# A change to a kernel

A Trainium2 kernel in raw Bass. Each change is traced through the code before it is run; then its result is given, and at the end why.

## The inputs

From the reference program:

~~~python
D_MODEL = 1024
BATCH = 1
SEQ = 512
DEPTH = 2
MIX_WIDTH = D_MODEL
GDN_HEADS = 4
GDN_DK = D_MODEL // 8
GDN_DV = D_MODEL // 8
GDN_CONV = 4
GDN_CHUNK = 64
GDN_QK = GDN_HEADS * GDN_DK
GDN_V = GDN_HEADS * GDN_DV
SC_WIDTH = D_MODEL // 4
SC_CONV = 3
DIFF_HEADS = 4
DIFF_DV = D_MODEL // 16
DIFF_DQK = DIFF_DV // 2
DIFF_QK = DIFF_HEADS * 2 * DIFF_DQK
DIFF_V = DIFF_HEADS * DIFF_DV
ATTN_BLOCK = 128
REL_BUCKETS = 32
REL_MAX_DIST = 128
PEER_HEADS = 8
PEER_KEYS = 128
PEER_EXPERTS = PEER_KEYS * PEER_KEYS
PEER_TOPK = 16
PEER_DKEY = D_MODEL // 4
PEER_BLOCK = 128
EPS = 1e-6
IN_SPLITS = (GDN_QK, GDN_QK, GDN_V, GDN_V, GDN_HEADS, GDN_HEADS,
             SC_WIDTH, SC_WIDTH, SC_WIDTH,
             DIFF_QK, DIFF_QK, DIFF_V)
IN_WIDTH = 2 * GDN_QK + 2 * GDN_V + 2 * GDN_HEADS + 3 * SC_WIDTH + 2 * DIFF_QK + DIFF_V
kernel_name = 'hybrid_gdn_shortconv_diffattn_peer'
_drawn_inputs = setup_inputs
def setup_inputs(seed: int = 0) -> dict:
    key = jax.random.key(seed)
    ks = jax.random.split(key, 20)
    f32 = jnp.float32
    def nrm(k, shape, scale):
        return jax.random.normal(k, shape, f32) * scale
    dt = jnp.exp(jax.random.uniform(ks[6], (DEPTH, GDN_HEADS), f32, math.log(1e-3), math.log(1e-1)))
    return {
        'x': nrm(ks[0], (BATCH, SEQ, D_MODEL), 1.0),
        'rel_bias': nrm(ks[1], (REL_BUCKETS, DIFF_HEADS), 0.5),
        'attn_norm': 1.0 + nrm(ks[2], (DEPTH, D_MODEL), 0.02),
        'w_in': nrm(ks[3], (DEPTH, D_MODEL, IN_WIDTH), D_MODEL ** -0.5),
        'gdn_conv': nrm(ks[4], (DEPTH, GDN_CONV, 2 * GDN_QK + GDN_V), GDN_CONV ** -0.5),
        'gdn_a_log': jnp.log(jax.random.uniform(ks[5], (DEPTH, GDN_HEADS), f32, 1.0, 16.0)),
        'gdn_dt_bias': dt + jnp.log(-jnp.expm1(-dt)),
        'gdn_out_norm': 1.0 + nrm(ks[7], (DEPTH, GDN_DV), 0.02),
        'sc_conv': nrm(ks[8], (DEPTH, SC_CONV, SC_WIDTH), SC_CONV ** -0.5),
        'diff_q_norm': 1.0 + nrm(ks[9], (DEPTH, DIFF_DQK), 0.02),
        'diff_k_norm': 1.0 + nrm(ks[10], (DEPTH, DIFF_DQK), 0.02),
        'diff_lambda': nrm(ks[11], (DEPTH, 4, DIFF_DQK), 0.1),
        'diff_subln': 1.0 + nrm(ks[12], (DEPTH, DIFF_DV), 0.02),
        'w_out': nrm(ks[13], (DEPTH, MIX_WIDTH, D_MODEL), MIX_WIDTH ** -0.5),
        'ffn_norm': 1.0 + nrm(ks[14], (DEPTH, D_MODEL), 0.02),
        'peer_wq': nrm(ks[15], (DEPTH, D_MODEL, PEER_HEADS * PEER_DKEY), D_MODEL ** -0.5),
        'peer_keys': nrm(ks[16], (DEPTH, PEER_HEADS, 2, PEER_KEYS, PEER_DKEY // 2), (PEER_DKEY // 2) ** -0.5),
        'peer_u': nrm(ks[17], (DEPTH, PEER_EXPERTS, D_MODEL), D_MODEL ** -0.5),
        'peer_v': nrm(ks[18], (DEPTH, PEER_EXPERTS, D_MODEL), 0.25),
    }
def setup_inputs(seed=0):
    import zlib
    import numpy as np
    out = dict(_drawn_inputs(seed))
    spreads = {}
    factors = {'gdn_out_norm': 3.085, 'diff_q_norm': 3.234, 'diff_k_norm': 3.213, 'diff_subln': 3.407}
    for name, (base, spread) in spreads.items():
        noise = np.random.default_rng([zlib.crc32(name.encode()), seed]).standard_normal(out[name].shape)
        drawn = base * np.exp(spread * noise) if base else spread * noise
        out[name] = jnp.asarray(drawn.astype(out[name].dtype))
    for name, factor in factors.items():
        out[name] = (out[name] * factor).astype(out[name].dtype)
    return out
~~~

## The kernel

This version passes the check below. Parts that the changes do not touch are left out, as marked.

~~~python
import math
from contextlib import ExitStack
import concourse.bass as bass
import numpy as np
from concourse import mybir
P = 128
D = 1024
SEQ = 512
DEPTH = 2
TILES = SEQ // P
PAIRS = DEPTH * TILES
KC = D // P
EPS = 1e-6
GH = 4
TAPS = 4
SC_TAPS = 3
IN_W = 3592
C_Z, C_B, C_A, C_SC, C_DQ, C_DV = 1536, 2048, 2052, 2056, 2824, 3336
BLK = IN_W // 8
BUCKETS = 32
MASK_ROW = BUCKETS
ROWS_OH = 64
MASKED = -1e30
GW = 1024
STRIP = 896
EXPERTS = 16384
TOPK = 16
PH = 8
K = PH * TOPK
UNIT = 4
HALF = K // 2
NV = HALF // UNIT
EARLY = 4
SLOTS = 16
LEVELS = 7
WSLOTS = 4
W_ITEMS = 28
PG, PA, P_CW, P_SW, P_ON, P_QG, P_SUB, P_NA, P_DT, P_LAM, P_OFF = 0, 1024, 1032, 1080, 1086, 1214, 1278, 1342, 1346, 1350, 1351
P_W = 1352
PROJ = {"solo": (["nT0", "nT1"] + [f"pj{b}" for b in range(4)], [f"pj{b}" for b in range(4, 8)]),
        "lead": (["nT0", "nT1", "kT0", "kT1"] + [f"{n}{b}" for b in range(4) for n in ("pj", "pk")], [f"{n}{b}" for b in range(4, 8) for n in ("pj", "pk")]),
        "follow": ([], [])}
MIXERS = (["sT0", "sT1", "gcum", "grow"]
# ... lines 44 to 48 left out
SELECT = "sc:G r0:V r1:V r2:CV r3:V r5:V r9:V r11:V r13:V r15:V r17:V r20:V r21:V"
PLAN = {
# ... lines 51 to 60 left out
def sequence(plan, first=False):
    out, row, n = [], 0, dict.fromkeys("ULHGCS", 0)
    n["V"] = EARLY
    for part in plan.split():
        where, kinds = part.split(":")
        for kind in kinds:
            if not (first and kind == "V" and n["V"] < NV):
                out.append((where, kind, n[kind], row))
                row += {"U": 1, "V": UNIT}.get(kind, 0)
            n[kind] += 1
    assert n["U"] == K and n["V"] in (2 * NV + EARLY, 3 * NV) and [n[k] for k in "LHGCS"] == [1, 1, 2, 2, 1] and row % SLOTS == 0
    return out
def rows_of(seq):
    return [(kind, n) for _, kind, n, _ in seq for _ in range({"U": 1, "V": UNIT}.get(kind, 0))]
ORDER = {**{m: sequence(PLAN[m]) for m in PLAN}, "first": sequence(PLAN["first"], True), "solo": []}
LAST = rows_of(ORDER["first"])[-SLOTS:]
assert all(rows_of(ORDER[m])[-SLOTS:] == LAST for m in ("lead", "follow"))
QUARTER = P // UNIT
WBUFS = 4
AHEAD = 2
BANKS = 4
TAIL_PRODUCTS = {**{f"op{b}": 16 + 2 * b for b in range(2)}, **{f"wq{b}": 20 + 2 * b for b in range(4)}}
PRODUCTS = {"solo": {**{f"pj{b}": 2 * b for b in range(8)}, **TAIL_PRODUCTS, **{f"pk{b}": W_ITEMS + 2 * b for b in range(8)}}, "lead": {**{f"pk{b}": 2 * b for b in range(8)}, **TAIL_PRODUCTS},
            "follow": TAIL_PRODUCTS}
FIRST_ITEM = {"solo": 0, "lead": 0, "follow": 16}
BANK, FULL = {}, {}
for _mode, (_a, _b) in PROJ.items():
    _g = _a + ["xT0", "xT1", "xT2"] + _b + MIXERS + (["kT0", "kT1"] + [f"pk{b}" for b in range(8)] if _mode == "solo" else [])
    BANK[_mode] = {n: (i % BANKS, i // BANKS + 1) for i, n in enumerate(_g)}
    FULL[_mode] = {n: sum(i % BANKS == k % BANKS and m not in PRODUCTS[_mode] for k, m in enumerate(_g[:i + 1])) for i, n in enumerate(_g)}
def build(nc, x, rel_bias, attn_norm, w_in, gdn_conv, gdn_a_log, gdn_dt_bias, gdn_out_norm, sc_conv, diff_q_norm,
# ... lines 92 to 94 left out
    ALU = mybir.AluOpType
    ACT = mybir.ActivationFunctionType
    AX = mybir.AxisListType.X
    ctx = ExitStack()
    with ctx:
        def sb(name, cols, dt=f32):
            return ctx.enter_context(nc.sbuf_tensor(name, [P, cols], dt))
        def sem(name):
            return ctx.enter_context(nc.semaphore(name))
# ... lines 104 to 110 left out
        proj, projB = sb("proj", IN_W), sb("projB", IN_W)
        par = sb("par", P_W)
# ... lines 113 to 122 left out
        hist = sb("hist", 12 * 3)
# ... lines 124 to 129 left out
        ar = sb("arena", 5672)
        work = [ctx.enter_context(nc.psum_tensor(f"work{b}", [P, 512], f32)) for b in range(BANKS)]
        accs = ctx.enter_context(nc.psum_tensor("accs", [P, D], f32))
        n2U = ctx.enter_context(nc.psum_tensor("n2U", [P, D], f32))
        acc = [accs[:, 512 * c:512 * c + 512] for c in range(2)]
        idle = acc + [n2U[:, 512 * c:512 * c + 512] for c in range(2)]
        step_names = ["var_ready", "sd_ready", "h_copied", "ssq_ready",
                      "conv_in", "conv_done", "silu_done", "gate_arg", "gate_exp", "gate_ln", "g_ready", "gc_ready",
                      "eg_ready", "et_arg", "et_ready", "qk_scaled", "kb_ready", "qg_ready", "kd_ready", "mx_ready", "TT_ready",
                      "at_ready", "wT_negated", "state_ready", "z_silu", "y_ready", "ysc_ready", "dqk_ready", "kv_stored", "window_ready",
                      "lg_ready", "exp_ready", "attn_ready", "yd_ready",
                      "acc_read", "gb_sig"]
        late_names = ["dve_chain", "normed", "par_loaded", "keys_loaded", "gates_arg", "gates_exp", "gelu_ready", "gated", "coef_ready"]
        cur = [0]
        class Turn:
            def __init__(self, sets, always=()):
                self.sets, self.always = sets, always
            def __getitem__(self, key):
                return self.always[key] if key in self.always else self.sets[cur[0]][key]
        S = Turn([{n: sem(f"{n}_{p}") for n in late_names} for p in range(2)], {n: sem(n) for n in step_names})
        full = Turn([[sem(f"bank_full{b}_{p}") for b in range(BANKS)] for p in range(2)])
        free = Turn([[sem(f"bank_free{b}_{p}") for b in range(BANKS)] for p in range(2)])
        TURN = {"solo": 0, "lead": 0, "follow": 1, None: 0}
        def turn(a, first):
            cur[0] = 1 if first else TURN[a]
        def stale():
            p = 1 - cur[0]
            return list(S.always.values()) + list(S.sets[p].values()) + full.sets[p] + free.sets[p]
# ... lines 158 to 163 left out
        pro_load, pro_bias, pro_misc, pro_pool, pro_dve, pro_pe, pro_scr, pro_done = (sem(n) for n in (
            "pro_load", "pro_bias", "pro_misc", "pro_pool", "pro_dve", "pro_pe", "pro_scr", "pro_done"))
        pro_key, pro_keyT, pro_act, pro_exp, pro_lam = (sem(n) for n in ("pro_key", "pro_keyT", "pro_act", "pro_exp", "pro_lam"))
        pro_strip, pro_gain, pro_taps, pro_rest = sem("pro_strip"), sem("pro_gain"), sem("pro_taps"), sem("pro_rest")
        pro_chain, met, pro_ffn = sem("pro_chain"), sem("steps_met"), sem("pro_ffn")
        def v3(ap, b, c):
            return ap.rearrange("p (b c) -> p b c", b=b, c=c)
        def rep(ap, axis, n):
            s = list(ap.shape)
            return ap.unsqueeze(axis).to_broadcast(s[:axis] + [n] + s[axis:])
        def layer(j):
            return j // TILES
        def cut(ap, size, i):
            return ap[:, bass.ds(i * size, size)]
        conv_x, conv_y, sT, xs, tapv = ar[:, 0:1572], ar[:, 1572:3108], ar[:, 3108:3876], ar[:, 3876:4136], ar[:, 4136:5672]
        sq, kb, qhT, khT, kbT, qgT = ar[:, 0:1024], ar[:, 1024:1536], ar[:, 1536:2048], ar[:, 2048:2560], ar[:, 2560:3072], ar[:, 3072:3584]
# ... lines 180 to 182 left out
        gbc, nwT, vnew, osb = proj[:, 0:512], kbT, xm, mxa
        qn, kn, vb = proj[:, 0:512], proj[:, 512:1024], proj[:, 1024:1536]
        nTk = ar[:, 3108:4132]
        win, lgs, aTs, qTa, dsq = ar[:, 0:2048], ar[:, 2048:4096], ar[:, 4096:5120], n2A[:, 0:256], n2A[:, 256:768]
        od, odsq = proj[:, 0:256], proj[:, 256:512]
# ... lines 188 to 203 left out
        def wslot(i, n):
            s = (i % WSLOTS) * 2048
            return wring[:, s:s + 4 * n].rearrange("p (k n) -> p k n", k=4)
        def schedule(eng, step):
            step(0, "solo", False)
            step(1, "follow", True, True)
            with eng.Fori(2, PAIRS - 1, 2) as t:
                step(t, "lead", True)
                step(t + 1, "follow", True)
            step(PAIRS, None, True)
        def items_before(t, mode):
            if mode == "solo":
                return W_ITEMS * t
            both = 2 * W_ITEMS - FIRST_ITEM["follow"]
            return both // 2 * (t - int(mode == "follow")) + (2 * W_ITEMS - both) + (W_ITEMS if mode == "follow" else 0)
        mode = ["solo"]
        def raw():
            return projB if mode[0] == "follow" else proj
        def par_of(l):
            return (par[:], par1)[l]
        def order(a, first):
            return ORDER["first" if first else a]
        def units_v(t, q):
            return 2 * NV * (t - 1) + q - NV
        def halves(ap, c):
            return ap[:, HALF * c:HALF * c + HALF].rearrange("p (j q) -> p q j", q=UNIT)
        def quarter(i):
            return slice(QUARTER * i, QUARTER * i + QUARTER)
        def columns(c, o):
            return slice(HALF * c + NV * o, HALF * c + NV * o + NV)
        def row_count(t, row, first):
            return 16 * (row // SLOTS + 1 + (0 if first else 2 * K // SLOTS * (t - 1) - UNIT * (NV - EARLY) // SLOTS))
        def unit_of(q):
            return (q - NV) % (2 * NV)
        block = ctx.enter_context(nc.Block())
        @block.sync
        def _(sp):
            h3, x3 = hbuf[:].rearrange("p (t d) -> p t d", t=TILES), x[0].rearrange("(t p) d -> p t d", p=P)
            sp.dma_start(h3[:, 0:1], x3[:, 0:1]).then_inc(pro_load, 16)
            sp.dma_start(par[:, PA:PA + KC], attn_norm[0].rearrange("(k p) -> p k", p=P), allow_slow_non_contiguous=True).then_inc(pro_gain, 16)
            sp.dma_start(bucket_of[0:ROWS_OH], bucket_onehot).then_inc(pro_bias, 16)
            sp.dma_start(bias_of[0:BUCKETS], rel_bias).then_inc(pro_bias, 16)
# ... lines 246 to 259 left out
            def weights(j, mode, first=False):
                for i in range(FIRST_ITEM[mode], W_ITEMS + (16 if mode == "solo" else 0)):
                    if first and i == 16:
                        sp.dma_start(v3(keys_in, 32, P), peer_keys.rearrange("l h p n d -> n (l h p) d")).then_inc(pro_key, 16)
                        sp.dma_start(h3[:, 1:TILES], x3[:, 1:TILES]).then_inc(pro_rest, 16)
                    if first and i == 20:
                        tables()
# ... lines 267 to 288 left out
        def _(pool):
            n = [0]
            def link(ins):
                n[0] += 1
                ins.then_inc(pro_pool, 1)
                pool.wait_ge(pro_pool, n[0])
# ... lines 295 to 338 left out
            def gather(table, idx, row):
                s = row % SLOTS
                nc.gpsimd.indirect_dma_start(ring[:, s * D:(s + 1) * D], None, table, bass.IndirectOffsetOnAxis(ap=idx, axis=0)).then_inc(row_in[s], 16)
            def step(t, a, gathered, first=False):
                if not gathered:
# ... lines 344 to 362 left out
        def _(act):
            now = [0]
            def filled(name):
                b, o = BANK[mode[0]][name]
                if name in PRODUCTS[mode[0]]:
                    act.wait_ge(w_used, items_before(now[0], mode[0]) + PRODUCTS[mode[0]][name] - FIRST_ITEM[mode[0]] + 2)
                else:
                    act.wait_ge(full[b], FULL[mode[0]][name])
                return work[b]
            def empty(name, dst, cols, scale=None, src=None):
                w = filled(name)
                s = w[:, 0:cols] if src is None else src(w)
                kw = {} if scale is None else {"scale": scale}
                nc.scalar.activation(dst, s, ACT.Copy, **kw).then_inc(free[BANK[mode[0]][name][0]], 1)
            def got(name, dst):
                empty(name, dst, 512)
            def got_normed(name, dst, i):
                w = filled(name)
                for k in range(4):
                    ins = nc.scalar.activation(dst[:, P * k:P * k + P], w[:, P * k:P * k + P], ACT.Copy, scale=par[:, PA + 4 * i + k:PA + 4 * i + k + 1])
                ins.then_inc(free[BANK[mode[0]][name][0]], 1)
            roots = [0]
            def root(n):
                roots[0] += 1
                act.wait_ge(S["var_ready"], roots[0])
                nc.scalar.activation(sd[:, 0:n], var[:, 0:n], ACT.Sqrt).then_inc(S["sd_ready"], 1)
            def coef_blocks(t, first, q):
                if not (first and q < NV + WBUFS):
                    act.wait_ge(usedV, units_v(t, q + 1 - WBUFS))
                if q % NV == 0:
                    act.wait_ge(S["coef_ready"], q // NV)
                for r in range(UNIT):
                    d, kk = UNIT * (q % WBUFS) + r, UNIT * unit_of(q) + r
                    nc.scalar.activation(wv[:, d * QUARTER:(d + 1) * QUARTER], stack[:], ACT.Copy, scale=coefR[:, kk:kk + 1]).then_inc(blocks_ready, 1)
            def blocks_to(t, first, q):
                for i in range(q if q % NV == 0 else q + AHEAD, min(q + AHEAD, q // NV * NV + NV - 1) + 1):
                    coef_blocks(t, first, i)
            def stage_a(j, mix, u, first):
# ... lines 401 to 404 left out
                if not follow:
                    act.wait_ge(S["h_copied"], 1)
                    nc.scalar.activation(proj[:, 1024:2048], proj[:, 0:1024], ACT.Square, accum_out=ssq[:, 0:1]).then_inc(S["ssq_ready"], 1)
                    root(1)
                mix("n1")
                if lead:
                    act.wait_ge(S["h_copied"], 2)
                    nc.scalar.activation(proj[:, 2048:3072], n2A[:], ACT.Square, accum_out=ssq[:, 0:1]).then_inc(S["ssq_ready"], 1)
                    root(1)
                if not follow:
# ... lines 415 to 419 left out
                def proj_out(b):
                    mix(f"pj{b}")
                    if follow:
                        return
                    empty(f"pj{b}", proj[:, b * BLK:(b + 1) * BLK], BLK)
                    if lead:
                        empty(f"pk{b}", projB[:, b * BLK:(b + 1) * BLK], BLK)
                for b in range(4):
                    proj_out(b)
                for i in range(3):
                    empty(f"xT{i}", v3(conv_x, 12, 131)[:, 4 * i:4 * i + 4, 3:131], 512, src=lambda w: v3(w[:], 4, P))
                mix("xT")
                proj_out(4)
                act.wait_ge(S["gate_arg"], 1)
                nc.scalar.activation(beta, raw()[:, C_B:C_B + 4], ACT.Sigmoid).then_inc(S["gb_sig"], 1)
                nc.scalar.activation(ga1, ga1, ACT.Exp).then_inc(S["gate_exp"], 1)
                proj_out(5)
                act.wait_ge(S["gate_arg"], 2)
                nc.scalar.activation(ga2, ga1, ACT.Ln).then_inc(S["gate_ln"], 1)
                proj_out(6)
                act.wait_ge(S["conv_done"], 1)
                nc.scalar.activation(conv_y, conv_y, ACT.Silu).then_inc(S["silu_done"], 1)
                nc.scalar.activation(raw()[:, C_Z:C_Z + 512], raw()[:, C_Z:C_Z + 512], ACT.Silu).then_inc(S["z_silu"], 1)
                proj_out(7)
                got("sT0", sT[:, 0:512])
                empty("sT1", sT[:, 512:768], 256)
# ... lines 446 to 449 left out
                nc.scalar.activation(egl, gl, ACT.Exp).then_inc(S["eg_ready"], 1)
                nc.scalar.activation(ed, gdif, ACT.Exp).then_inc(S["eg_ready"], 1)
                act.wait_ge(S["et_arg"], 1)
                nc.scalar.activation(et, et, ACT.Exp).then_inc(S["et_ready"], 1)
                for i in range(3):
                    got(f"cN{i}", proj[:, 512 * i:512 * i + 512])
                mix("cN")
                root(8)
                mix("kbT")
                got("qhT", qhT)
                got("khT", khT)
                got("kbT", kbT)
                got("qgT", qgT)
                mix("X0")
                for m in range(1, LEVELS):
                    mix(f"L{m}")
                    if m == 3:
                        root(16)
                    if m == LEVELS - 1:
                        w = filled("dT")
                        jj = j % TILES
                        nc.scalar.activation(qTa, w[:, 0:256], ACT.Copy)
                        kdst = v3(keyT[:], 2, SEQ)[:, :, bass.ds(jj * P, P)]
                        nc.scalar.activation(kdst, v3(w[:, 256:512], 2, P), ACT.Copy).then_inc(free[BANK[mode[0]]["dT"][0]], 1)
                        nc.scalar.activation(vcache[:, bass.ds(jj * 256, 256)], raw()[:, C_DV:C_DV + 256], ACT.Copy).then_inc(S["kv_stored"], 1)
                    got(f"X{m}", xm)
                mix("wT")
                empty("wT", nwT, 512, scale=-1.0)
                got("vn", vnew)
                mix("vn")
                got("oo", osb)
                root(4)
                mix("sn")
                if not u:
                    act.wait_ge(pro_strip, 64)
                for h in range(4):
                    o = h * STRIP + 384
                    jj = j % TILES
                    nc.scalar.activation(win[:, 512 * h:512 * h + 512], strip[:, bass.ds(o - 128 * jj, 512)], ACT.Copy).then_inc(S["window_ready"], 1)
                got("yT", nT[:, 0:512])
                mix("y")
                for h in range(4):
# ... lines 492 to 496 left out
                    if h:
                        mix(f"at{h}")
                        got(f"aT{h-1}", aTs[:, 512 * ((h - 1) % 2):512 * ((h - 1) % 2) + 512])
                        empty(f"pv{h-1}", od[:, 64 * (h - 1):64 * h], 64, scale=lrec[:, 2 * h - 2:2 * h - 1])
                got("aT3", aTs[:, 512:1024])
                empty("pv3", od[:, 192:256], 64, scale=lrec[:, 6:7])
                mix("pv3")
                root(4)
                empty("zT", nT[:, 768:1024], 256)
                mix("op0")
                mix("op1")
                act.wait_ge(S["lg_ready"], 8)
                if not u:
                    act.wait_ge(pro_scr, 16 * 7)
                act.dma_start(keysT, keys_scr[bass.ds(layer(j), 1)].rearrange("o p n -> p (o n)")).then_inc(S["keys_loaded"], 16)
                mix("nm")
                act.wait_ge(S["h_copied"], {"solo": 2, "lead": 3, "follow": 1}[mode[0]])
                nc.scalar.activation(junk, n2A[:], ACT.Square, accum_out=ssq[:, 0:1]).then_inc(S["ssq_ready"], 1)
                root(1)
                for i in range(2):
                    got(f"mT{i}", nT[:, 512 * i:512 * i + 512])
                if solo:
                    act.wait_ge(pro_rest, 16)
                    nc.scalar.activation(projB[:, 0:D], hbuf[:, D:2 * D], ACT.Square, accum_out=ssq[:, 0:1]).then_inc(S["ssq_ready"], 1)
                    root(1)
                    act.wait_ge(S["normed"], 3)
# ... lines 523 to 532 left out
                def second_out(blocks):
                    for b in blocks:
                        if solo:
                            empty(f"pk{b}", projB[:, b * BLK:(b + 1) * BLK], BLK)
# ... lines 537 to 539 left out
                if follow and not first:
                    act.wait_ge(S["normed"], 1)
                    act.dma_start(par[:], par_scr[1:2].rearrange("o p n -> p (o n)")).then_inc(S["par_loaded"], 16)
                for c in range(2):
                    for i in range(8):
# ... lines 545 to 552 left out
            def by_quarter(dst, src, c):
                for q in range(UNIT):
                    for o in range(UNIT):
                        ins = nc.scalar.activation(halves(dst, c)[quarter(o), q, :], src[quarter(q), columns(c, o)], ACT.Copy)
                return ins
            def row_numbers(t, first, c):
                if c and not first:
                    act.wait_ge(usedV, units_v(t, NV))
                act.wait_ge(idx_ready, 2 * t - 1 + c)
                by_quarter(idxR[:], idxU, c).then_inc(idxR_ready, 1)
            def coefs(c):
                act.wait_ge(S["gated"], c + 1)
                by_quarter(coefR[:], hid, c).then_inc(S["coef_ready"], 1)
            def gelu(t, c):
                act.wait_ge(usedU, K * (t - 1) + HALF * (c + 1))
                h = hid[:, HALF * c:HALF * c + HALF]
                nc.scalar.activation(h, h, ACT.Gelu).then_inc(S["gelu_ready"], 1)
            def finish(t, a, first):
                if a == "follow" and not first:
                    act.wait_ge(S["par_loaded"], 16)
                act.drain().then_inc(act_end, 1)
                act.wait_ge(step_go, t + 1)
                act.sem_inc(met, 1)
            def exps():
                act.wait_ge(pro_misc, 16 * 17)
                for l in range(DEPTH):
                    na = par_of(l)[:, P_NA:P_NA + 4]
                    nc.scalar.activation(na, na, ACT.Exp).then_inc(pro_exp, 1)
                act.wait_ge(pro_lam, 1)
                nc.scalar.activation(small[:, 0:4], small[:, 0:4], ACT.Exp).then_inc(pro_exp, 1)
            def strips_out():
                for i in range(8):
                    act.wait_ge(pro_pe, i + 1)
                    nc.scalar.activation(keys_out[:, 512 * i:512 * i + 512], idle[i % 4], ACT.Copy).then_inc(pro_act, 1)
            def keys_back(i0):
                act.wait_ge(pro_strip, 64)
                for i in range(i0, i0 + 4):
                    act.wait_ge(pro_pe, 9 + i)
                    nc.scalar.activation(keys_out[:, 512 * i:512 * i + 512], idle[i % 4], ACT.Copy).then_inc(pro_keyT, 1)
            def prepare(name):
                if name == "pj2":
                    exps()
                if name == "conv":
                    strips_out()
                if name in ("at1", "at2"):
                    keys_back(4 * int(name[2]) - 4)
# ... lines 599 to 604 left out
                def mix(name):
                    if not gathered:
                        prepare(name)
                    for where, kind, n, _ in order(a, first):
                        if gathered and where == name and kind == "V":
                            blocks_to(t, first, n)
                        if gathered and where == name and kind == "G":
                            gelu(t, n)
                        if gathered and where == name and kind in "LH":
                            row_numbers(t, first, "LH".index(kind))
                        if gathered and where == name and kind == "C":
                            coefs(n)
# ... lines 617 to 623 left out
        def _(pe):
            def fill(name):
                b, o = BANK[mode[0]][name]
                if o > 1:
                    pe.wait_ge(free[b], o - 1)
                return work[b]
            def filled(name, ins):
                ins.then_inc(full[BANK[mode[0]][name][0]], 1)
            def out_of(name):
                b, o = BANK[mode[0]][name]
                pe.wait_ge(free[b], o)
            def flip(name, blocks, cols=P):
                w = fill(name)
                for i, s in enumerate(blocks):
                    ins = nc.tensor.transpose(w[:, i * P:(i + 1) * P], s, ident[:])
                filled(name, ins)
            def blocks(ap, n):
                return [ap[:, i * P:(i + 1) * P] for i in range(n)]
            def heads(name, pairs):
                w = fill(name)
                for i, (l, r) in enumerate(pairs):
                    ins = nc.tensor.matmul(w[:, i * P:(i + 1) * P], l, r, start=True, stop=True)
                filled(name, ins)
            def rows_v(t, first, q, row):
                if q == NV and not first:
                    pe.wait_ge(S["acc_read"], 1)
                pe.wait_ge(blocks_ready, UNIT * units_v(t, q + 1))
                for r in range(UNIT):
                    pe.wait_ge(row_in[(row + r) % SLOTS], row_count(t, row + r, first))
                for c in range(2):
                    for r in range(UNIT):
                        d, s = UNIT * (q % WBUFS) + r, (row + r) % SLOTS
                        ins = nc.tensor.matmul(acc[c][quarter(r), :], wv[:, d * QUARTER:(d + 1) * QUARTER], ring[:, s * D + 512 * c:s * D + 512 * c + 512],
                                               start=(unit_of(q) == 0), stop=(unit_of(q) == 2 * NV - 1))
                ins.then_inc(usedV, 1)
# ... lines 659 to 671 left out
            def stage_a(j, mix):
# ... lines 673 to 769 left out
                def logits(h):
                    for m in range(2):
                        name = f"lg{h}{m}"
                        w = fill(name)
                        b, o = h // 2, 32 * (2 * (h % 2) + m)
                        filled(name, nc.tensor.matmul(w[:], qTa[o:o + 32, b * P:(b + 1) * P], keyT[o:o + 32, b * SEQ:(b + 1) * SEQ], start=True, stop=True))
                def turned(h):
                    pe.wait_ge(S["attn_ready"], h + 1)
                    lg = lgs[:, (h % 2) * 1024:(h % 2) * 1024 + 512]
                    flip(f"aT{h}", blocks(lg, 4))
                def values(h):
                    out_of(f"aT{h}")
                    w = fill(f"pv{h}")
                    for kt in range(TILES):
                        ins = nc.tensor.matmul(w[:, 0:64], aTs[:, 512 * (h % 2) + kt * P:512 * (h % 2) + (kt + 1) * P],
                                               vcache[:, kt * 256 + 64 * h:kt * 256 + 64 * h + 64], start=(kt == 0), stop=(kt == 3))
                    filled(f"pv{h}", ins)
# ... lines 787 to 807 left out
                mix("nm")
                pe.wait_ge(S["normed"], {"solo": 2, "lead": 3, "follow": 1}[mode[0]])
                for i in range(2):
                    flip(f"mT{i}", blocks(n2A[:, 512 * i:512 * i + 512], 4))
# ... lines 812 to 835 left out
            def tap_columns():
                pe.wait_ge(pro_misc, 16 * 17)
                for b in range(12):
                    nc.tensor.transpose(accs[:, b * 8:(b + 1) * 8], taps[0:8, b * P:(b + 1) * P], ident[0:8, 0:8])
                for b in range(2):
                    ins = nc.tensor.transpose(accs[:, 128 + b * 8:134 + b * 8], sctaps[0:6, b * P:(b + 1) * P], ident[0:6, 0:6])
                ins.then_inc(pro_taps, 1)
            def bias_strips():
                pe.wait_ge(pro_dve, 1)
                pe.wait_ge(pro_done, 1)
                for h in range(4):
                    for q in range(2):
                        i = 2 * h + q
                        if i >= 4:
                            pe.wait_ge(pro_act, i - 3)
                        nc.tensor.matmul(idle[i % 4], bias_wide[0:ROWS_OH, h * P:(h + 1) * P], bucket_of[0:ROWS_OH, 512 * q:512 * q + 512],
                                         start=True, stop=True).then_inc(pro_pe, 1)
            def key_columns(i0):
                pe.wait_ge(pro_key, 16)
                for i in range(i0, i0 + 4):
                    pe.wait_ge(pro_act, min(8, i + 5))
                    if i >= 4:
                        pe.wait_ge(pro_keyT, i - 3)
                    for a in range(4):
                        b = 4 * i + a
                        ins = nc.tensor.transpose(idle[i % 4][:, a * P:(a + 1) * P], keys_in[:, b * P:(b + 1) * P], ident[:])
                    ins.then_inc(pro_pe, 1)
            def prepare(name):
                if name == "pj2":
                    tap_columns()
                if name == "conv":
                    bias_strips()
                if name in ("at1", "at2"):
                    key_columns(4 * int(name[2]) - 4)
# ... lines 870 to 876 left out
                def mix(name):
                    if not gathered:
                        prepare(name)
                    for where, kind, n, row in order(a, first):
                        if gathered and where == name and kind == "V":
                            rows_v(t, first, n, row)
# ... lines 883 to 891 left out
        def _(dve):
            count = {}
            V = nc.vector
            def link(ins, signal="dve_chain"):
                if isinstance(signal, str):
                    count[signal] = count.get(signal, 0) + 1
                    signal = (S[signal], count[signal])
                ins.then_inc(signal[0], 1)
                dve.wait_ge(*signal)
            def filled(name, j=None):
                b, o = BANK[mode[0]][name]
                if name in PRODUCTS[mode[0]]:
                    dve.wait_ge(w_used, items_before(j, mode[0]) + PRODUCTS[mode[0]][name] - FIRST_ITEM[mode[0]] + 2)
                else:
                    dve.wait_ge(full[b], FULL[mode[0]][name])
                return work[b], (free[b], o)
            def emptied(name):
                b, o = BANK[mode[0]][name]
                dve.wait_ge(free[b], o)
            roots = [0]
            def root(n, width):
                V.tensor_scalar(var[:, 0:n], ssq[:, 0:n], 1.0 / width, EPS, ALU.mult, ALU.add).then_inc(S["var_ready"], 1)
                roots[0] += 1
                dve.wait_ge(S["sd_ready"], roots[0])
                link(V.reciprocal(rstd[:, 0:n], sd[:, 0:n]))
            def squares(tmp, ap, n, w):
                link(V.tensor_tensor(tmp, ap, ap, ALU.mult))
                link(V.tensor_reduce(ssq[:, 0:n], v3(tmp, n, w), AX, ALU.add))
            def dot(t, first, kk, row):
                s = row % SLOTS
                dve.wait_ge(row_in[s], row_count(t, row, first))
                rw = ring[:, s * D:(s + 1) * D]
                V.tensor_tensor_reduce(out=rw, in0=rw, in1=n2U[:], scale=1.0, scalar=0.0, op0=ALU.mult, op1=ALU.add,
                                       accum_out=hid[:, kk:kk + 1]).then_inc(usedU, 1)
            def top16(n, w, src, vals, inds, mix, r):
# ... lines 927 to 943 left out
            def stage_a(j, mix, u, first):
                jj = j % TILES
                lead, follow = mode[0] == "lead", mode[0] == "follow"
                if not follow:
                    link(V.tensor_copy(proj[:, 0:1024], cut(hbuf, D, jj)), "h_copied")
                mix("n0")
                V.tensor_copy(ccur, cut(carry, 1, j))
                V.tensor_copy(coff, par[:, P_OFF:P_OFF + 1])
                x3, y3, t3 = v3(conv_x, 12, 131), v3(conv_y, 12, P), v3(tapv, 12, P)
                link(V.tensor_copy(x3[:, :, 0:3], v3(hist[:], 12, 3)))
                if not follow:
                    dve.wait_ge(S["ssq_ready"], 1)
                    root(1, D)
                    V.tensor_scalar(proj[:, 0:1024], proj[:, 0:1024], rstd[:, 0:1], None, ALU.mult).then_inc(S["normed"], 1)
                if lead:
                    link(V.tensor_copy(n2A[:], cut(hbuf, D, (j + 1) % TILES)), "h_copied")
# ... lines 960 to 963 left out
                for b in range(4):
                    mix(f"pj{b}")
                for i in range(3):
                    emptied(f"xT{i}")
                cw = v3(par[:, P_CW:P_CW + 48], 12, TAPS)
                def tap(t):
                    link(V.tensor_tensor(t3, x3[:, :, t:t + P], rep(cw[:, :, t], 2, P), ALU.mult))
                    link(V.tensor_tensor(y3, y3, t3, ALU.add), "conv_done" if t == TAPS - 1 else "dve_chain")
                link(V.tensor_tensor(y3, x3[:, :, 0:P], rep(cw[:, :, 0], 2, P), ALU.mult))
                tap(1)
                mix("xT")
                mix("pj4")
                if not follow:
                    emptied("pj4")
                link(V.tensor_tensor(xa, raw()[:, C_A:C_A + 4], par[:, P_DT:P_DT + 4], ALU.add))
                link(V.tensor_scalar(ga1, xa, -1.0, None, ALU.mult))
                link(V.tensor_tensor(ga1, ga1, xa, ALU.min), "gate_arg")
                tap(2)
                mix("pj5")
                dve.wait_ge(S["gate_exp"], 1)
# ... lines 984 to 1007 left out
                w, fr = filled("grow")
                link(V.tensor_tensor(v3(et, 4, P), v3(w[:], 4, P), rep(gc, 2, P), ALU.subtract), fr)
                link(V.tensor_scalar(et, et, 0.0, None, ALU.min), "et_arg")
                mix("cN")
                emptied("cN0")
                emptied("cN1")
                qk = proj[:, 0:1024]
                squares(sq, qk, 8, P)
                root(8, 1.0)
                link(V.tensor_scalar(rstd[:, 0:4], rstd[:, 0:4], P ** -0.5, None, ALU.mult))
                link(V.tensor_tensor(v3(qk, 8, P), v3(qk, 8, P), rep(rstd[:, 0:8], 2, P), ALU.mult), "qk_scaled")
                dve.wait_ge(S["gb_sig"], 1)
                link(V.tensor_tensor(v3(kb, 4, P), v3(kn, 4, P), rep(beta, 2, P), ALU.mult), "kb_ready")
                emptied("cN2")
                link(V.tensor_tensor(v3(vb, 4, P), v3(vb, 4, P), rep(beta, 2, P), ALU.mult))
                mix("kbT")
                dve.wait_ge(S["eg_ready"], 3)
# ... lines 1025 to 1035 left out
                def level(m):
                    link(V.scalar_tensor_tensor(out=v3((mxa, mxb)[m % 2], 4, P), in0=rep(depth[:], 1, 4), scalar=m + 1.0, in1=v3(lt, 4, P),
                                                op0=ALU.is_equal, op1=ALU.mult), "mx_ready")
# ... lines 1039 to 1043 left out
                filled("qgT")
                link(V.tensor_tensor(v3(ttm, 4, P), rep(ident[:], 1, 4), v3(mxa, 4, P), ALU.subtract), "TT_ready")
                dqk = raw()[:, C_DQ:C_DQ + 512]
                for m in range(1, LEVELS):
                    if m + 1 < LEVELS:
                        level(m + 1)
                    mix(f"L{m}")
                    if m == 2:
                        squares(dsq, dqk, 16, 32)
                    if m == 3:
                        root(16, 32)
                        link(V.tensor_tensor(v3(dqk, 16, 32), v3(dqk, 16, 32), rep(rstd[:, 0:16], 2, 32), ALU.mult))
                        d4 = dqk.rearrange("p (a b c) -> p a b c", a=2, b=8)
                        link(V.tensor_tensor(d4, d4, rep(v3(par[:, P_QG:P_QG + 64], 2, 32), 2, 8), ALU.mult), "dqk_ready")
                    if m < LEVELS - 1:
                        w, fr = filled(f"D{m}")
# ... lines 1060 to 1064 left out
                w, fr = filled("sn")
                link(V.tensor_tensor(v3(state[:], 4, P), v3(state[:], 4, P), rep(egl, 2, P), ALU.mult))
                link(V.tensor_tensor(state[:], state[:], w[:], ALU.add), fr)
                link(V.tensor_scalar(state[:], state[:], ccur, None, ALU.mult))
                mix("sn")
                emptied("oo")
                squares(dsq, osb, 4, P)
                root(4, P)
                link(V.tensor_tensor(v3(osb, 4, P), v3(osb, 4, P), rep(rstd[:, 0:4], 2, P), ALU.mult))
                link(V.tensor_tensor(v3(osb, 4, P), v3(osb, 4, P), rep(par[:, P_ON:P_ON + P], 1, 4), ALU.mult))
                dve.wait_ge(S["z_silu"], 1)
                link(V.tensor_tensor(osb, osb, raw()[:, C_Z:C_Z + 512], ALU.mult), "y_ready")
                mix("y")
                def logits(h):
                    dve.wait_ge(S["window_ready"], 4)
                    if h >= 2:
                        filled(f"aT{h-2}")
                    for m in range(2):
                        w, fr = filled(f"lg{h}{m}")
                        i = 2 * h + m
                        o = ((h % 2) * 2 + m) * 512
                        link(V.tensor_tensor_reduce(out=lgs[:, o:o + 512], in0=w[:], in1=win[:, 512 * h:512 * h + 512], scale=1.0, scalar=-3e38,
                                                    op0=ALU.add, op1=ALU.max, accum_out=lmax[:, i:i + 1]), fr)
                        link(V.tensor_scalar(lneg[:, i:i + 1], lmax[:, i:i + 1], -1.0, None, ALU.mult), "lg_ready")
                def attend(h):
                    dve.wait_ge(S["exp_ready"], 2 * h + 2)
                    o = (h % 2) * 1024
                    link(V.reciprocal(lrec[:, 2 * h:2 * h + 2], lsum[:, 2 * h:2 * h + 2]))
                    link(V.tensor_scalar(lcoef[:, h:h + 1], lrec[:, 2 * h + 1:2 * h + 2], par[:, P_LAM:P_LAM + 1], lsum[:, 2 * h:2 * h + 1], ALU.mult, ALU.mult))
                    link(V.scalar_tensor_tensor(out=lgs[:, o:o + 512], in0=lgs[:, o + 512:o + 1024], scalar=lcoef[:, h:h + 1], in1=lgs[:, o:o + 512],
                                                op0=ALU.mult, op1=ALU.add), "attn_ready")
# ... lines 1096 to 1098 left out
                    mix(f"at{h}")
                    attend(h - 1)
                attend(3)
                mix("pv3")
                for h in range(4):
                    emptied(f"pv{h}")
                squares(odsq, od, 4, 64)
                root(4, 64)
                link(V.tensor_tensor(v3(od, 4, 64), v3(od, 4, 64), rep(rstd[:, 0:4], 2, 64), ALU.mult))
                link(V.tensor_tensor(v3(od, 4, 64), v3(od, 4, 64), rep(par[:, P_SUB:P_SUB + 64], 1, 4), ALU.mult), "yd_ready")
                for i in range(2):
                    mix(f"op{i}")
                    w, fr = filled(f"op{i}", j)
# ... lines 1112 to 1114 left out
                mix("nm")
                dve.wait_ge(S["ssq_ready"], {"solo": 2, "lead": 3, "follow": 1}[mode[0]])
                root(1, D)
                link(V.scalar_tensor_tensor(out=n2A[:], in0=n2A[:], scalar=rstd[:, 0:1], in1=par[:, PG:PG + D],
# ... lines 1119 to 1128 left out
            def select(c, mix):
                def part(ap, n):
                    return ap[:, n * c:n * c + n]
                o, hc = 11 * c, slice(PH // 2 * c, PH // 2 * c + PH // 2)
# ... lines 1133 to 1160 left out
                link(V.scalar_tensor_tensor(out=ea, in0=ea, scalar=float(P), in1=eb, op0=ALU.mult, op1=ALU.add))
                V.tensor_scalar(part(idxU[:], HALF), ea, coff, None, ALU.add).then_inc(idx_ready, 1)
                dve.wait_ge(S["gates_exp"], c + 1)
                link(V.tensor_reduce(gs, b3, AX, ALU.add))
# ... lines 1165 to 1167 left out
            def sums_in(t, q):
                dve.wait_ge(usedV, units_v(t, q))
                hh = cut(hbuf, D, (t - 2) % TILES if q == NV else TILES - 1)
                link(V.tensor_tensor(hh, hh, accs[:], ALU.add), "acc_read")
            def gated_by(c):
                dve.wait_ge(S["gelu_ready"], c + 1)
                h = slice(HALF * c, HALF * c + HALF)
                link(V.tensor_tensor(hid[:, h], hid[:, h], gateU[:, h], ALU.mult), "gated")
            def meet(t, first=False):
                dve.drain().then_inc(dve_drained, 1)
                dve.wait_ge(dve_drained, t + 2)
                dve.wait_ge(act_end, t + 2)
                dve.wait_ge(pe_end, t + 2)
                dve.sem_inc(met, 1)
                dve.sem_inc(step_go, 1)
# ... lines 1183 to 1187 left out
                def mix(name):
                    if not gathered and name == "n1":
                        prepare()
                    if not gathered and name == "nm":
                        dve.wait_ge(pro_ffn, 32)
                        dve.wait_ge(pro_rest, 16)
                    for where, kind, n, row in order(a, first):
                        if not gathered or where != name:
                            continue
                        if kind == "U":
                            dot(t, first, n, row)
                        if kind == "S" and not first:
                            sums_in(t, NV)
                        if kind == "C":
                            gated_by(n)
                        if kind == "S" and not a:
                            dve.sem_inc(out_ready, 1)
# ... lines 1205 to 1213 left out
            def plink(ins):
                n[0] += 1
                ins.then_inc(pro_chain, 1)
                dve.wait_ge(pro_chain, n[0])
            def prepare():
# ... lines 1219 to 1246 left out
                dve.wait_ge(pro_bias, 32)
                V.tensor_copy(v3(bias_wide[0:BUCKETS], 4, P), rep(bias_of[0:BUCKETS], 2, P)).then_inc(pro_dve, 1)
                dve.wait_ge(pro_exp, 3)
                for l in range(DEPTH):
# ... lines 1251 to 1263 left out
_INS = ["x", "rel_bias", "attn_norm", "w_in", "gdn_conv", "gdn_a_log", "gdn_dt_bias", "gdn_out_norm", "sc_conv", "diff_q_norm",
        "diff_k_norm", "diff_lambda", "diff_subln", "w_out", "ffn_norm", "peer_wq", "peer_keys", "peer_u", "peer_v"]
def _bucket_onehot():
    half = BUCKETS // 2
    d = SEQ - 1 - np.arange(GW)
    n = np.maximum(d, 0)
    large = half + (np.log(np.maximum(n, half).astype(np.float32) / np.float32(half)) / np.float32(math.log(128 / half))
                    * np.float32(BUCKETS - half)).astype(np.int32)
    bucket = np.where(n < half, n, np.minimum(large, BUCKETS - 1))
    bucket = np.where(d >= 0, bucket, MASK_ROW)
    oh = np.zeros((ROWS_OH, GW), np.float32)
    oh[bucket, np.arange(GW)] = 1.0
    return oh
def kernel(**inputs):
# ... lines 1278 to 1283 left out
    for name in _INS + ["bucket_onehot"]:
        a = _np.ascontiguousarray(inputs[name] if name in inputs else _bucket_onehot())
        arrays[f"in_{name}"] = a
        args.append(nc.dram_tensor(f"in_{name}", a.shape, _mybir.dt.from_np(a.dtype), kind="ExternalInput").ap())
    args.append(nc.dram_tensor("out_0", (1, SEQ, D), _mybir.dt.float32, kind="ExternalOutput").ap())
    args.append(nc.dram_tensor("strip_scr", (4, P, GW), _mybir.dt.float32).ap())
    args.append(nc.dram_tensor("keys_scr", (DEPTH, P, 2048), _mybir.dt.float32).ap())
    args.append(nc.dram_tensor("par_scr", (DEPTH, P, P_W), _mybir.dt.float32).ap())
    args.append(nc.dram_tensor("proj_scr", (P, IN_W), _mybir.dt.float32).ap())
# ... lines 1293 to 1296 left out
~~~

## The check

Each version is built for the chip and then run in the instruction-level simulator with its race detector on. The run must end, and the outputs must be finite and agree with the reference within bounds. A version can fail by a data race, a semaphore race, a deadlock, NaN or inf, wrong values, a read of memory that it has not written, or a refusal by the build. The simulator fills memory that was never written with NaN and refuses most reads of bytes that still belong to an earlier tile.

## Change 1, to the kernel above

~~~diff
--- before.py
+++ after.py
@@ -138,7 +138,7 @@
                       "eg_ready", "et_arg", "et_ready", "qk_scaled", "kb_ready", "qg_ready", "kd_ready", "mx_ready", "TT_ready",
                       "at_ready", "wT_negated", "state_ready", "z_silu", "y_ready", "ysc_ready", "dqk_ready", "kv_stored", "window_ready",
                       "lg_ready", "exp_ready", "attn_ready", "yd_ready",
-                      "acc_read", "gb_sig"]
+                      "acc_read", "gb_sig", "squared", "tap_made", "tap_added"]
         late_names = ["dve_chain", "normed", "par_loaded", "keys_loaded", "gates_arg", "gates_exp", "gelu_ready", "gated", "coef_ready"]
         cur = [0]
         class Turn:
@@ -428,14 +428,24 @@
                     proj_out(b)
                 for i in range(3):
                     empty(f"xT{i}", v3(conv_x, 12, 131)[:, 4 * i:4 * i + 4, 3:131], 512, src=lambda w: v3(w[:], 4, P))
+                def tap(t):
+                    if t > 1:
+                        act.wait_ge(S["tap_added"], t - 1)
+                    for b in range(12):
+                        ins = nc.scalar.activation(v3(tapv, 12, P)[:, b, :], v3(conv_x, 12, 131)[:, b, t:t + P], ACT.Copy,
+                                                   scale=par[:, P_CW + TAPS * b + t:P_CW + TAPS * b + t + 1])
+                    ins.then_inc(S["tap_made"], 1)
+                tap(1)
                 mix("xT")
                 proj_out(4)
                 act.wait_ge(S["gate_arg"], 1)
                 nc.scalar.activation(beta, raw()[:, C_B:C_B + 4], ACT.Sigmoid).then_inc(S["gb_sig"], 1)
                 nc.scalar.activation(ga1, ga1, ACT.Exp).then_inc(S["gate_exp"], 1)
+                tap(2)
                 proj_out(5)
                 act.wait_ge(S["gate_arg"], 2)
                 nc.scalar.activation(ga2, ga1, ACT.Ln).then_inc(S["gate_ln"], 1)
+                tap(3)
                 proj_out(6)
                 act.wait_ge(S["conv_done"], 1)
                 nc.scalar.activation(conv_y, conv_y, ACT.Silu).then_inc(S["silu_done"], 1)
@@ -453,6 +463,8 @@
                 nc.scalar.activation(et, et, ACT.Exp).then_inc(S["et_ready"], 1)
                 for i in range(3):
                     got(f"cN{i}", proj[:, 512 * i:512 * i + 512])
+                    if i == 1:
+                        nc.scalar.activation(sq, proj[:, 0:1024], ACT.Square).then_inc(S["squared"], 1)
                 mix("cN")
                 root(8)
                 mix("kbT")
@@ -460,6 +472,7 @@
                 got("khT", khT)
                 got("kbT", kbT)
                 got("qgT", qgT)
+                nc.scalar.activation(dsq, raw()[:, C_DQ:C_DQ + 512], ACT.Square).then_inc(S["squared"], 1)
                 mix("X0")
                 for m in range(1, LEVELS):
                     mix(f"L{m}")
@@ -478,6 +491,7 @@
                 got("vn", vnew)
                 mix("vn")
                 got("oo", osb)
+                nc.scalar.activation(dsq, osb, ACT.Square).then_inc(S["squared"], 1)
                 root(4)
                 mix("sn")
                 if not u:
@@ -500,6 +514,7 @@
                         empty(f"pv{h-1}", od[:, 64 * (h - 1):64 * h], 64, scale=lrec[:, 2 * h - 2:2 * h - 1])
                 got("aT3", aTs[:, 512:1024])
                 empty("pv3", od[:, 192:256], 64, scale=lrec[:, 6:7])
+                nc.scalar.activation(odsq, od, ACT.Square).then_inc(S["squared"], 1)
                 mix("pv3")
                 root(4)
                 empty("zT", nT[:, 768:1024], 256)
@@ -914,8 +929,8 @@
                 roots[0] += 1
                 dve.wait_ge(S["sd_ready"], roots[0])
                 link(V.reciprocal(rstd[:, 0:n], sd[:, 0:n]))
-            def squares(tmp, ap, n, w):
-                link(V.tensor_tensor(tmp, ap, ap, ALU.mult))
+            def squares(i, tmp, n, w):
+                dve.wait_ge(S["squared"], i)
                 link(V.tensor_reduce(ssq[:, 0:n], v3(tmp, n, w), AX, ALU.add))
             def dot(t, first, kk, row):
                 s = row % SLOTS
@@ -967,11 +982,11 @@
                     emptied(f"xT{i}")
                 cw = v3(par[:, P_CW:P_CW + 48], 12, TAPS)
                 def tap(t):
-                    link(V.tensor_tensor(t3, x3[:, :, t:t + P], rep(cw[:, :, t], 2, P), ALU.mult))
-                    link(V.tensor_tensor(y3, y3, t3, ALU.add), "conv_done" if t == TAPS - 1 else "dve_chain")
+                    dve.wait_ge(S["tap_made"], t)
+                    link(V.tensor_tensor(y3, y3, t3, ALU.add), "conv_done" if t == TAPS - 1 else "tap_added")
                 link(V.tensor_tensor(y3, x3[:, :, 0:P], rep(cw[:, :, 0], 2, P), ALU.mult))
+                mix("xT")
                 tap(1)
-                mix("xT")
                 mix("pj4")
                 if not follow:
                     emptied("pj4")
@@ -1012,7 +1027,7 @@
                 emptied("cN0")
                 emptied("cN1")
                 qk = proj[:, 0:1024]
-                squares(sq, qk, 8, P)
+                squares(1, sq, 8, P)
                 root(8, 1.0)
                 link(V.tensor_scalar(rstd[:, 0:4], rstd[:, 0:4], P ** -0.5, None, ALU.mult))
                 link(V.tensor_tensor(v3(qk, 8, P), v3(qk, 8, P), rep(rstd[:, 0:8], 2, P), ALU.mult), "qk_scaled")
@@ -1049,7 +1064,7 @@
                         level(m + 1)
                     mix(f"L{m}")
                     if m == 2:
-                        squares(dsq, dqk, 16, 32)
+                        squares(2, dsq, 16, 32)
                     if m == 3:
                         root(16, 32)
                         link(V.tensor_tensor(v3(dqk, 16, 32), v3(dqk, 16, 32), rep(rstd[:, 0:16], 2, 32), ALU.mult))
@@ -1068,7 +1083,7 @@
                 link(V.tensor_scalar(state[:], state[:], ccur, None, ALU.mult))
                 mix("sn")
                 emptied("oo")
-                squares(dsq, osb, 4, P)
+                squares(3, dsq, 4, P)
                 root(4, P)
                 link(V.tensor_tensor(v3(osb, 4, P), v3(osb, 4, P), rep(rstd[:, 0:4], 2, P), ALU.mult))
                 link(V.tensor_tensor(v3(osb, 4, P), v3(osb, 4, P), rep(par[:, P_ON:P_ON + P], 1, 4), ALU.mult))
@@ -1102,7 +1117,7 @@
                 mix("pv3")
                 for h in range(4):
                     emptied(f"pv{h}")
-                squares(odsq, od, 4, 64)
+                squares(4, odsq, 4, 64)
                 root(4, 64)
                 link(V.tensor_tensor(v3(od, 4, 64), v3(od, 4, 64), rep(rstd[:, 0:4], 2, 64), ALU.mult))
                 link(V.tensor_tensor(v3(od, 4, 64), v3(od, 4, 64), rep(par[:, P_SUB:P_SUB + 64], 1, 4), ALU.mult), "yd_ready")
~~~

### Trace

1. Hunks, in order.
   - `step_names`: adds `squared`, `tap_made`, `tap_added`.
   - ACT `stage_a`: adds a `tap(t)` of 12 Copy activations, reading `conv_x` (ar 0:1572) and `par` columns and writing `tapv` (ar 4136:5672). It is called after the `xT` evacuations, after `gate_exp` and after `gate_ln`.
   - ACT: Square of `proj[:, 0:1024]` into `sq` (ar 0:1024), after `got("cN1")`.
   - ACT: Square of raw C_DQ (2824:3336) into `dsq` (n2A 256:768), after `got("qgT")`.
   - ACT: Square of `osb` into `dsq`, after `got("oo")`.
   - ACT: Square of `od` (proj 0:256) into `odsq` (proj 256:512), after `pv3`.
   - DVE `squares`: the multiply is dropped and a wait on `squared` with index 1 to 4 is added.
   - DVE `tap`: the multiply is dropped and a wait on `tap_made` is added; `tap(1)` moves behind `mix("xT")`.
   - Four `squares` call sites get an index and lose the source.

2. Semaphore space and counts. `step_names` grows from 36 to 39. The printed others are 18 late names, 16 bank ones and about 20 prologue ones, plus hidden groups such as the 16 of `row_in`. That is below the 256 on the core, of which some are reserved. The three names sit in `S.always`, which `stale()` lists for every turn, so the counts restart with each step as `ssq_ready` does. The clear itself is in left-out lines.

3. Do the tap counts close? `ins.then_inc(S["tap_made"], 1)` sits on the twelfth activation only, so the values are 1, 2, 3. DVE waits t = 1, 2, 3. DVE increments `tap_added` at t = 1 and 2, and t = 3 signals `conv_done` instead. ACT waits `t - 1` = 1 at t = 2 and 2 at t = 3. Each wait has one producer, and the counts fit.

4. Is there a cycle? ACT: evacuate xT, tap(1), wait `gate_arg` 1, Exp, tap(2), wait `gate_arg` 2, Ln, tap(3), wait `conv_done`. DVE: emptied xT, y3 of tap 0, tap(1), gate arguments, tap(2), wait `gate_exp`. DVE tap(2) needs ACT tap(2), which needs `tap_added` 1 and the Exp, and the Exp needs only `gate_arg` 1, already given. DVE's third tap is in left-out lines; after `gate_arg` 2 it needs ACT tap(3), which follows Ln. In program order no loop appears.

5. Do the `squared` counts close? ACT issues them in the order sq, dsq, dsq, odsq, hence 1 to 4. DVE waits at cN, L2, sn and pv3 with 1, 2, 3, 4. The second is now early, before `mix("X0")`, while DVE reads at m == 2. The third write of `dsq` comes after ACT's `root(16)`, which waits a `var_ready` that DVE issues after the linked reduction of the second. So the write after read on `dsq` is ordered.

6. Operands. ACT takes a per-partition `[P, 1]` scale; `par[:, P_CW + TAPS * b + t]` runs from 1032+1 to 1032+47, inside the 48 tap columns, and matches `cw[:, b, t]`. `x3[:, b, t:t+P]` reaches column 130 of 131 at t = 3. `Square` is used already. All of it is fp32 in SBUF, so legality closes.

7. Who writes the bytes that ACT tap(1) reads, and what orders them? The last three ACT instructions before it are
   `empty(f"xT{i}", v3(conv_x, 12, 131)[:, 4 * i:4 * i + 4, 3:131], 512, ...)`,
   each with `then_inc(free[...], 1)`. Next, `if t > 1:` is false at t = 1, so no wait is issued. The first activation reads `conv_x[:, 0, 1:129]`, of which columns 3 to 128 come from xT0; b = 8 to 11 read what xT2 wrote. Between xT2's write and these reads stands no semaphore wait at all on ACT.

   Before the change the reader was DVE, which held `emptied(f"xT{i}")`, a wait for completion. DVE still holds it, but for its own first product; ACT never waits on `free`.

8. Does the ACT queue order a write before the next instruction's read? The Trainium skill's Vector-engine page says the pipeline drain is no data-visibility fence between consecutive instructions, and names a ScalarE accumulator output read stale as the next op's `scale` operand. Its page on ScalarE gives back-to-back ACTIVATEs that overlap by about 93 ns. FIFO issue therefore does not show here that a write has completed before the next instruction reads.

   The kernel treats ACT likewise. `coefs` increments `coef_ready` from ACT, and `coef_blocks`, on ACT, does `act.wait_ge(S["coef_ready"], q // NV)` before reading `coefR`: a self-wait whose only printed purpose is this order. On DVE most dependent pairs go through `link`, which waits on its own increment. Elsewhere ACT rereads its own output after a round trip: `beta` from C_B waits `gate_arg` 1, which DVE gives after `emptied("pj4")`; the Silu of C_Z waits `conv_done`.

   So tap(1) reads `conv_x` unordered against ACT's own writes, in step 0 already. For b = 0 two other evacuations lie between, but b = 0 to 3 get no wait either, and b = 8 to 11 depend on the latest one.

9. Is the history part ordered? Columns 1 and 2 come from DVE's `link(V.tensor_copy(x3[:, :, 0:3], ...))`. In solo and lead, DVE's later `normed` leads through PE's transposes and the projections to ACT, which orders it. In follow no nT transposes are listed, and the wait on `full` for xT rests on PE lines that are left out. This stays open, and the failure of step 7 does not need it.

10. Square of `proj[:, 0:1024]`: `got("cN0")` and `got("cN1")` write exactly those columns on ACT, and the Square is the very next instruction, without a wait. It is the same unordered read after write. The write into `sq` over the old `conv_x` comes after `et_arg`, so after DVE's taps.

11. Square of C_DQ: blocks 6 and 7 of `proj`, evacuated by ACT many waits before (`et_arg` and several bank fills). DVE and PE waits on later `free` counts probably stand between; no immediate neighbour writes them. `n2A` columns 256:768 are written earlier than before, but other aliases may be in left-out lines.

12. Square of `osb`: `got("oo", osb)` is the preceding ACT instruction, and no wait stands between. Square of `od`: `empty("pv3", od[:, 192:256], ...)` immediately precedes it. Both repeat the fault. DVE's `emptied` calls follow only on DVE.

13. Weighing. Counts, legality and the wait graph close. Four new ACT reads follow ACT writes of the same SBUF bytes with no completion wait: `conv_x`, `proj`, `osb`, `od`. The first met is tap(1) on `conv_x` in step 0, and it does not depend on schedule. The remaining doubt is whether the detector counts ACT's in-order queue as ordering; the self-wait on `coef_ready` speaks against that. The forecast is a data race on `conv_x`.

Verdict before the run: it fails with a data race (chance of passing: 13 in 100).

### Result

The version failed with a data race.

~~~text
RaceCondition: Single-core race (core 0)
READ(arena) without proper synchronization with prior op WRITE(arena) which is Activation instruction #18, but this READ is only synchronized with Activation instructions through #17.
Prior Instruction I-5668 : ACT Activation wait:S[bank_full2_0]>=1 out=[dt.float32@arena_set+3:[[5672, 128], [131, 4], [1, 128]]] in=[dt.float32@work2_set:[[512, 128], [1, 512]], 0, 1, 0] func=ActivationFunctionType.Copy  update:S[bank_free2_0]++1
Current Instruction I-5673 : ACT Activation out=[dt.float32@arena_set+4136:[[5672, 128], [1, 128]]] in=[dt.float32@arena_set+1:[[5672, 128], [1, 128]], 0, dt.float32@par_set+1033:[[1352, 128], [1, 1]], 0] func=ActivationFunctionType.Copy 
~~~

## Trying a fix

Steps 7 and 8 found this fault. I-5668 is the Activation queue's #18, the xT0 evacuation from `work2`; I-5673 is `tap(1)`'s first read of `conv_x`, and ACT is synchronized only through #17. Steps 10 and 12 name the same slip for `proj`, `osb` and `od`; these are mended too.

~~~diff
--- before.py
+++ after.py
@@ -377,4 +377,7 @@
             def got(name, dst):
                 empty(name, dst, 512)
+            def emptied(name):
+                b, o = BANK[mode[0]][name]
+                act.wait_ge(free[b], o)
             def got_normed(name, dst, i):
                 w = filled(name)
@@ -430,6 +433,5 @@
                     empty(f"xT{i}", v3(conv_x, 12, 131)[:, 4 * i:4 * i + 4, 3:131], 512, src=lambda w: v3(w[:], 4, P))
                 def tap(t):
-                    if t > 1:
-                        act.wait_ge(S["tap_added"], t - 1)
+                    act.wait_ge(S["tap_added"], t)
                     for b in range(12):
                         ins = nc.scalar.activation(v3(tapv, 12, P)[:, b, :], v3(conv_x, 12, 131)[:, b, t:t + P], ACT.Copy,
@@ -465,4 +467,6 @@
                     got(f"cN{i}", proj[:, 512 * i:512 * i + 512])
                     if i == 1:
+                        emptied("cN0")
+                        emptied("cN1")
                         nc.scalar.activation(sq, proj[:, 0:1024], ACT.Square).then_inc(S["squared"], 1)
                 mix("cN")
@@ -492,4 +496,5 @@
                 mix("vn")
                 got("oo", osb)
+                emptied("oo")
                 nc.scalar.activation(dsq, osb, ACT.Square).then_inc(S["squared"], 1)
                 root(4)
@@ -515,4 +520,6 @@
                 got("aT3", aTs[:, 512:1024])
                 empty("pv3", od[:, 192:256], 64, scale=lrec[:, 6:7])
+                for h in range(4):
+                    emptied(f"pv{h}")
                 nc.scalar.activation(odsq, od, ACT.Square).then_inc(S["squared"], 1)
                 mix("pv3")
@@ -985,5 +992,5 @@
                     dve.wait_ge(S["tap_made"], t)
                     link(V.tensor_tensor(y3, y3, t3, ALU.add), "conv_done" if t == TAPS - 1 else "tap_added")
-                link(V.tensor_tensor(y3, x3[:, :, 0:P], rep(cw[:, :, 0], 2, P), ALU.mult))
+                link(V.tensor_tensor(y3, x3[:, :, 0:P], rep(cw[:, :, 0], 2, P), ALU.mult), "tap_added")
                 mix("xT")
                 tap(1)
~~~

`tap_added` now runs 1, 2, 3. Its first increment follows DVE's waits for all xT evacuations, its history copy and its `prepare` call, so it orders those writes before ACT's `tap(1)`. The Squares wait on the `free` counts that DVE already waits on, and no printed wait forms a cycle. The main remaining risk is the earlier write of `dsq` into `n2A` before `mix("X0")`, where a left-out alias may still be live. Chance of passing: 77 in 100.

The patched version passed the check.

The run confirms that the patched lines end the race on `conv_x` and that no other fault showed; it was not run on a chip. The patch cures the fault, but with more order than needed: ACT's `tap(1)` now also waits for DVE's first product, so those two no longer overlap. No run tested the waits before the Squares of `proj`, `osb` and `od` alone, so they are not proven separately. The rest of the change stays.

## Why change 1 failed

The rule is the detector's own: queue order on one engine does not count for a read after a write, and a wait or an explicit drain must cover the write. Before the change DVE read these bytes, behind `emptied(f"xT{i}")`.

On a chip the result is unclear. The Trainium skill's Vector-engine page measured stale same-engine reads with no operation between, including a ScalarE accumulator output. For DVE it says one intervening operation removes the staleness. Here two evacuations lie between the pair, and other ACT pairs are not covered (not run).

The trace in hindsight. The forecast was right. Step 7 decided it, quoting `if t > 1:` and the missing completion wait; step 8's self-wait on `coef_ready` correctly showed that ACT queue order is not enough. The result settles step 13's doubt whether the detector counts that order. Steps 10 and 12 name further unordered reads of `proj`, `osb` and `od`; no message shows them, and the patched version waits at each. Step 9 rested on left-out lines and stays open for follow; the patched version's wait on `tap_added` comes after DVE's history copy in every mode. Step 6 checked the range of `par` but not who fills it in step 0; the writer is likely in the left-out lines of DVE's `prepare`. Its call `mix("n1")` on DVE is not printed either, so it is likely, but not shown, that it comes before that increment.

To carry over. When work moves from an engine that waited on a producer's semaphore to the producer engine itself, check that a wait or an explicit drain covers its write before it rereads those bytes. The wait may be on its own increment, or on another engine's increment that follows the write's completion. Check too that its reads are ordered after the writes of every operand that the old engine had written itself.
